# A change to a kernel

A Trainium2 kernel in raw Bass. Each change is traced through the code before it is run; then its result is given, and at the end why.

## The inputs

From the reference program:

~~~python
D_MODEL = 1024
BATCH = 1
SEQ = 512
DEPTH = 1
DEC_BATCH = 1
DEC_SEQ = 256
PAST_LEN = 128
HEAD_DIM = 64
A_Q_HEADS = 8
A_KV_HEADS = 2
A_GROUP = A_Q_HEADS // A_KV_HEADS
B_WINDOWS = (128, 512, 2048)
B_DILATIONS = (1, 4, 16)
B_N_GROUPS = len(B_WINDOWS)
B_HEADS_PER_GROUP = 4
B_HEADS = B_N_GROUPS * B_HEADS_PER_GROUP
D_FF = 4 * D_MODEL
GRID_W = 64
AXIAL_THETA = 10000.0
PARTIAL_THETA = 500000.0
PARTIAL_ROPE_DIM = HEAD_DIM // 4
Q_BLOCK = 128
EPS = 1e-6
A_Q_W = A_Q_HEADS * HEAD_DIM
A_KV_W = A_KV_HEADS * HEAD_DIM
B_W = B_HEADS * HEAD_DIM
B_OUT_W = B_HEADS_PER_GROUP * HEAD_DIM
IN_SPLITS = (A_Q_W, A_KV_W, A_KV_W, B_W, B_W, B_W, D_MODEL, D_MODEL)
IN_W = sum(IN_SPLITS)
kernel_name = "hybrid_axial_gqa_dilated_encoder"
_drawn_inputs = setup_inputs
def setup_inputs(seed: int = 0) -> dict:
    key = jax.random.key(seed)
    ks = jax.random.split(key, 13)
    f32 = jnp.float32
    def w(k, shape, fan_in):
        return jax.random.normal(k, shape, f32) * (fan_in ** -0.5)
    def gain(k, shape):
        return 1.0 + 0.02 * jax.random.normal(k, shape, f32)
    return {
        "x_prompt": jax.random.normal(ks[0], (BATCH, SEQ, D_MODEL), f32),
        "x_sample": jax.random.normal(ks[1], (DEC_BATCH, DEC_SEQ, D_MODEL), f32),
        "w_in": w(ks[2], (DEPTH, D_MODEL, IN_W), D_MODEL),
        "w_a_out": w(ks[3], (DEPTH, A_Q_W, D_MODEL), A_Q_W),
        "w_b_out": w(ks[4], (DEPTH, B_OUT_W, D_MODEL), B_OUT_W),
        "w_out": w(ks[5], (DEPTH, D_MODEL, D_MODEL), D_MODEL),
        "g_mix": gain(ks[6], (DEPTH, D_MODEL)),
        "q_gain": gain(ks[7], (DEPTH, HEAD_DIM)),
        "k_gain": gain(ks[8], (DEPTH, HEAD_DIM)),
        "g_mlp": gain(ks[9], (DEPTH, D_MODEL)),
        "w_up": w(ks[10], (DEPTH, D_MODEL, D_FF), D_MODEL),
        "w_down": w(ks[11], (DEPTH, D_FF, D_MODEL), D_FF),
        "g_final": gain(ks[12], (D_MODEL,)),
    }
def setup_inputs(seed=0):
    import zlib
    import numpy as np
    out = dict(_drawn_inputs(seed))
    spreads = {}
    factors = {'g_mix': 8.0, 'q_gain': 8.0, 'k_gain': 8.0, 'g_mlp': 9.121, 'g_final': 8.251}
    for name, (base, spread) in spreads.items():
        noise = np.random.default_rng([zlib.crc32(name.encode()), seed]).standard_normal(out[name].shape)
        drawn = base * np.exp(spread * noise) if base else spread * noise
        out[name] = __import__('jax').numpy.asarray(drawn.astype(out[name].dtype))
    for name, factor in factors.items():
        out[name] = (out[name] * factor).astype(out[name].dtype)
    return out
~~~

## The kernel

This version passes the check below. Parts that the changes do not touch are left out, as marked.

~~~python
from contextlib import ExitStack
import numpy as np
import concourse.bass as bass
from concourse import mybir
F32 = mybir.dt.float32
F32R = mybir.dt.float32r
ALU = mybir.AluOpType
ACT = mybir.ActivationFunctionType
AX_X = mybir.AxisListType.X
P = 128
D = 1024
KC = D // P
TILES, PROMPT_TILES = 6, 4
TOK = TILES * P
PROMPT, SAMPLE = 512, 256
HALF = TOK // 2
HD = 64
# ... lines 18 to 20 left out
COLS = 512
# ... lines 22 to 30 left out
GW = B_HEADS * HD
STAT_A = TILES * A_HEADS
STAT_B = TILES * B_HEADS
STATS = STAT_A + B_GROUPS * STAT_B
RING_SHIFT = 4
U_A11, U_S1, U_S2, U_S3, U_A22, U_A12, U_S4 = range(7)
U_LO_AT = [U_A12, U_S1, U_S2, U_S3, U_A22, U_A12, U_S4]
U_HI_SLOTS = 4
U_LO_POOL, U_LO_DVE = [U_A11, U_A22, U_S4], [U_S1, U_S2, U_S3, U_A12, U_A12]
U_HI_ORDER = [(U_A11, 0), (U_S1, 0), (U_S2, 0), (U_S3, 0), (U_A22, 0), (U_A12, 0), (U_A12, 1), (U_S4, 0)]
U_SUMS = [(U_S3, 0), (U_S1, 0), (U_S3, 1), (U_S1, 1), (U_S2, 0), (U_S2, 1), (U_S4, 0), (U_S4, 1)]
SQUARES = [(U_A11, 0), (U_A11, 1), ("early A22", 0), (U_A22, 0), ("early A22", 1), (U_A22, 1), (U_S1, 0), (U_S1, 1),
           (U_A12, 0), (U_A12, 1)]
PIECES = [(U_A11, 0), (U_A11, 1), (U_A22, 0), (U_A22, 1), (U_S1, 0), (U_S1, 1), (U_A12, 0), (U_A12, 1)]
UP = [("A11", "B11", "A", True), ("A12", "B21", "E", True), ("S2", "T2", "A", False), ("S1", "T1", "C", True),
      ("S3", "T3", "A", False), ("S4", "B22", "C", False), ("A22", "T4", "A", False)]
DOWN = [("B11", "X", True), ("T1", "Y", True), ("T2", "X", False), ("T3", "X", False), ("T4", "X", False),
        ("B21", "Z", True), ("B22", "Y", False)]
ADDS = [(0, 0), (1, 1), (0, 1), (1, 1), (1, 0), (0, 0), (0, 1)]
DOWN_ORDER = [(r, n) for n in range(5) for r in range(3)] + [(r, n) for r in range(3) for n in (5, 6)]
UP_COUNT, DOWN_COUNT = 2 * len(UP), len(DOWN_ORDER)
W_NAMES = [w for w, _, _, _ in UP] + [w for w, _, _ in DOWN]
# ... lines 53 to 60 stand in the diff
    return DOWN_ORDER.index((r, n)) + 1
def down_end(n):
    return max(down_at(r, n) for r in range(3))
FINISHED = [(3, down_at(0, 4)), (4, down_at(1, 4)), (5, down_at(2, 4)), (0, down_at(0, 6)), (1, down_at(1, 6)),
# ... lines 65 to 85 left out
def attention_units():
# ... lines 87 to 91 left out
    for t in range(PROMPT_TILES):
        lo, hi = max(0, t - 1), min(PROMPT_TILES - 1, t + 1)
        band += [("0", t, [(h, lo, hi - lo + 1)]) for h in range(B_HEADS)]
# ... lines 95 to 102 left out
def make_schedule():
# ... lines 104 to 107 left out
    steps, units, finished, turned, fresh = [], [], set(), set(), []
# ... lines 109 to 181 left out
    def rotated_unit(name, t, rate=0, between=None):
        unit(name, t, TILES, rate, between=between)
        waiting.append((name, t))
# ... lines 185 to 198 left out
    def take_keys():
        pieces[0] += 1
        if keys_left:
            t = keys_left.pop(0)
            steps.append(("take_kva", t))
            waiting.append(("kva", t))
# ... lines 205 to 230 left out
    def attend_or_turn():
# ... lines 232 to 234 left out
        if ("send_stats",) not in steps:
            steps.append(("send_stats",))
        c = next(left, None)
        if c is not None:
            steps.append(("split_a", c))
    for i in range(8):
# ... lines 241 to 243 left out
        if i == 7:
            steps.append(("fetch_stats",))
# ... lines 246 to 252 left out
    behind["gb0", 3].append(("sum_b", 0))
    for i, cs in {0: ["h0", "l0", "h1", "l1"], 1: ["h2", "l2", "h3", "l3"], 2: ["h4", "l4"], 4: ["h5", "l5"],
                  6: ["h6"], 7: ["l6", "h7", "l7"]}.items():
# ... lines 256 to 260 left out
    steps.append(("load_x",))
    for i in range(TILES):
        unit("wo0", i, TILES)
        if i == 3:
            steps.append(("sum_up",))
    steps.append(("load_gain",))
    for i in range(TILES):
        if i == 5:
            steps += [("part", "wo1", 5, 0, 4), ("turn2", 3, 0), ("turn2", 3, 1)]
        unit("wo1", i, TILES)
        steps.append(("norm2", i))
        if i < 4:
            steps += [("hi_up", i), ("norm2_late", i)]
        if i == 4:
# ... lines 275 to 281 stand in the diff
    def __init__(self):
        self.blocks, self.units, self.steps = make_schedule()
        self.chunks = [c for _, chunks in self.blocks for c in chunks]
        self.start, self.index, self.size = {}, {}, {}
        n = 0
        for b, (name, chunks) in enumerate(self.blocks):
            self.start[name], self.index[name], self.size[name] = n, b, len(chunks)
# ... lines 289 to 292 left out
        for s in self.steps:
            if s[0] == "unit":
                self.unit_no[s] = len(self.unit_no)
            elif s[0] in ("turn_qk", "turn_q", "turn_r", "turn_p", "spread", "turn2"):
# ... lines 297 to 299 left out
                elif s[0] not in ("turn_p", "turn_r", "spread", "turn2"):
                    self.split_no[s] = len(self.split_no)
        self.landed, self.landed_total = [], [0] * RING
        for n, c in enumerate(self.chunks):
            self.landed_total[n % RING] += 16 * len(c)
            self.landed.append(self.landed_total[n % RING])
def out_groups(units):
    group, n = [], -1
    for u, (branch, _, _) in enumerate(units):
        n += u % 2 == 0
        group.append(n)
# ... lines 311 to 313 left out
def build(nc, x_prompt, x_sample, w_in, w_a_out, w_b_out, w_out, g_mix, q_gain, k_gain, g_mlp, w_up,
          w_down, g_final, rope_a_tab, rope_b_tab, mask_tab, ident_tab, x_turned, g_turned, y_prompt, y_sample):
    plan = Plan()
    blocks, units, steps = plan.blocks, plan.units, plan.steps
# ... lines 318 to 325 left out
    with ExitStack() as ctx:
# ... lines 327 to 330 left out
        def placed(at, name, shape, dt=F32):
            hold = ExitStack()
            base = (nc.sbuf_base + 31) // 32 * 32
            assert at >= base
            if at > base:
                sb(hold, "under_" + name, [P, (at - base) // 4])
            out = sb(hold, name, shape, dt)
            assert nc.sbuf_base == at + 4 * int(np.prod(shape[1:]))
            hold.close()
            return out
        RING_AT = (nc.sbuf_base + 31) // 32 * 32
# ... lines 342 to 344 left out
        BLOCK, A_BLOCK, U_BLOCK = 1024 * 4, 4 * HALF * 4, 2 * HALF * 4
# ... lines 346 to 348 left out
        w_hi = [placed(RING_AT + j * BLOCK, f"w_hi{j}", [P, 1024], F32R) for j in range(4)]
        w_raw, w_lo = {}, {}
        w_at = [RING_AT + (4 + j) * BLOCK for j in range(4)] + [RING_HI_AT + (4 + j) * BLOCK for j in range(3)]
        for home, at in zip(W_HOMES[7:], w_at):
            w_raw[home] = placed(at, "raw_" + home, [P, 1024])
            w_lo[home] = placed(at, "lo_" + home, [P, 1024], F32R)
        a_hi, a_raw, a_lo = {}, {}, {}
        for j, name in enumerate(ACTS):
            at = RING_HI_AT + j * A_BLOCK if j < 2 else ACT_AT + (j - 2) * A_BLOCK
            a_hi[name] = placed(at, "a_hi_" + name, [P, 4, HALF], F32R)
        gain_mlp = placed(RING_HI_AT + 2 * A_BLOCK, "gain_mlp", [P, D])
        u_hi = [placed(ACT_AT + 5 * A_BLOCK + j * U_BLOCK, f"u_hi{j}", [P, 2, HALF], F32R) for j in range(U_HI_SLOTS)]
# ... lines 361 to 366 stand in the diff
        ring_lo = sb(ctx, "ring_lo", [P, RING, COLS], F32R)
        ring_hi = sb(ctx, "ring_hi", [P, RING, COLS], F32R)
        act_hi = sb(ctx, "act_hi", [P, KC, TOK], F32R)
# ... lines 370 to 379 left out
        rms = sb(ctx, "rms", [P, 2])
        k_ssq = sb(ctx, "k_ssq", [P, TILES * A_KV])
        k_rms = sb(ctx, "k_rms", [P, TILES * A_KV])
# ... lines 383 to 388 stand in the diff
        rope_qc = sb(ctx, "rope_qc", [P, PROMPT_TILES, HD])
        rope_qs = sb(ctx, "rope_qs", [P, PROMPT_TILES, HD])
        rope_kc = sb(ctx, "rope_kc", [P, PROMPT_TILES, HD])
# ... lines 392 to 460 left out
        for j, home in enumerate(W_HOMES[:7]):
# ... lines 462 to 480 left out
        xT_landed = [[sem(f"xT_landed{k}_{half}") for half in range(2)] for k in range(KC)]
# ... lines 482 to 537 left out
        w_summed = sem("w_summed")
        w_cut = sem("w_cut")
        w_ready = sem("w_ready")
# ... lines 541 to 545 left out
        up_done = sem("up_done")
# ... lines 547 to 554 left out
        down_done = sem("down_done")
# ... lines 556 to 567 left out
        def wait_bank(eng, sems, n):
            if n >= 2:
                eng.wait_ge(sems[n % 2], n // 2)
        def tokens_of(name, t):
            if name in ("v12", "qk1", "qk2"):
                return slice(t, PROMPT, 4) if t < PROMPT_TILES else slice(PROMPT + t - 4, TOK, 2)
            return slice(t * P, (t + 1) * P)
# ... lines 575 to 596 left out
        def wait_tok(eng, q):
            if q >= TILES:
                eng.wait_ge(turned, plan.turn_no[("turn_qk",) + rotations[max(q - TOK_BUFS, TILES - 1)]] + 1)
        def piece(k, half):
            return slice(None), k, slice(half * HALF, (half + 1) * HALF)
        def gate_no(name, i):
            return ["ga0", "gb0", "gb1", "ga1"].index(name) * 8 + i
# ... lines 604 to 609 left out
        hi_no = {s: j for j, s in enumerate(s for s in steps if s[0] == "turn2" and s[1] < 3)}
        def w_view(tensor, m):
            return tensor[:, :].rearrange("p (k c) -> p k c", c=2 * P if m < 7 else COLS)
        def wait_used(eng, i, m):
            if m < 7:
# ... lines 615 to 622 stand in the diff
            eng.wait_ge(u_summed, i * len(U_SUMS) + (U_SUMS.index((at, c)) + 1))
        def wait_landed(eng, i, name):
            eng.wait_ge(w_landed[name], i * 16 + 16)
        block = ctx.enter_context(nc.Block())
        @block.sync
        def _(sp):
            def load_chunks(ns):
                for n in ns:
                    if RING <= n < RING + KC:
                        sp.wait_ge(kva_done, TILES)
                    elif n >= RING:
                        sp.wait_ge(unit_done, block_end(plan.owner[n - RING]))
                    for matrix, row, col, width, at, part, rows in plan.chunks[n]:
                        sp.dma_start(ring_whole[part:part + rows, slot_of(n), at:at + width],
                                     matrices[matrix][row:row + rows, col:col + width]).then_inc(landed[n % RING], 16)
            def load_x(t):
                sp.dma_start(x_in[:, t, :], x_rows(t)).then_inc(x_landed[t], 16)
            def load_xT(k):
                for half in range(2):
                    sp.dma_start(xT[piece(k, half)], x_turned[k, :, half * HALF:(half + 1) * HALF])\
                      .then_inc(xT_landed[k][half], 16)
# ... lines 644 to 648 left out
            sp.dma_start(ident[:, :], ident_tab).then_inc(ident_in, 16)
            sp.dma_start(rope_raw[:, :, :, :], rope_a_tab).then_inc(rope_in, 16)
            sp.dma_start(qk_gain[:, 0, :], q_gain[0].partition_broadcast(P)).then_inc(rope_in, 16)
            sp.dma_start(qk_gain[:, 1, :], k_gain[0].partition_broadcast(P)).then_inc(rope_in, 16)
# ... lines 653 to 656 left out
            sp.dma_start(band_mask[:, :], mask_tab[:, 0:3 * P]).then_inc(tables_in, 16)
            sp.dma_start(class_mask[:, :, :],
                         mask_tab[:, 3 * P:].rearrange("p (m c) -> p m c", m=3)).then_inc(tables_in, 16)
            sp.dma_start(rope_b[:, :, :, :], rope_b_tab).then_inc(tables_in, 16)
            load_chunks(range(2 * KC, N_CHUNKS))
            def load_w(i, name):
                k, j = int(name[1]) - 1, int(name[2]) - 1
                if name[0] == "A":
                    src = w_up[j * 4 * P:(j + 1) * 4 * P, bass.ds(i * COLS + k * 2 * P, 2 * P)]
                    dst = w_view(w_raw[name], 0)
                else:
                    src = w_down[bass.ds(i * COLS + k * 2 * P, 2 * P), j * COLS:(j + 1) * COLS]
                    dst = w_view(w_raw[name], 7)
                sp.dma_start(dst, src.rearrange("(k p) c -> p k c", p=P)).then_inc(w_landed[name], 16)
            sp.wait_ge(mixed_done, 16)
            for name in ("A21", "A22", "A11", "A12"):
                load_w(0, name)
            sp.wait_ge(unit_done, N_UNITS)
# ... lines 675 to 682 stand in the diff
                    load_w(i, name)
            sp.wait_ge(up_done, MLP_STEPS * UP_COUNT)
            sp.dma_start(gain_fin[:, :], g_final.partition_broadcast(P)).then_inc(gain_fin_in, 16)
            for n, (t, _) in enumerate(FINISHED[:-1]):
                sp.wait_ge(y_ready, n + 1)
                sp.dma_start(y_rows(t), x2[:, t, :]).then_inc(y_out, 16)
            for j in range(2):
                t, cols = FINISHED[-1][0], slice(j * COLS, (j + 1) * COLS)
                sp.wait_ge(y_ready, TILES + j)
                sp.dma_start(y_rows(t)[:, cols], x2[:, t, cols]).then_inc(y_out, 16)
            sp.wait_ge(y_out, 16 * (TILES + 1))
        @block.gpsimd
        def _(pool):
            def cut_lo(slot):
                pool.tensor_tensor(ring_lo[:, slot, :], ring_whole[:, slot, :], ring_hi[:, slot, :].bitcast(F32),
                                   ALU.subtract).then_inc(lo_cut, 1)
            for s in steps:
                if s[0] == "hi":
                    n = s[1]
                    pool.wait_ge(hi_cut, n + 1)
                    cut_lo(slot_of(n))
                elif s[0] == "mix_lo" and s[1] < 6:
                    c = s[1]
# ... lines 706 to 711 stand in the diff
                if m in (0, 1):
                    wait_summed(pool, i, ("S3", "S4")[m])
                elif m in (7, 8, 9):
                    wait_summed(pool, i, ("T1", "T2", "T4")[m - 7])
                pool.tensor_tensor(w_lo[home][:, :], w_raw[home][:, :], w_hi[W_HI_SLOT[m]][:, :].bitcast(F32),
                                   ALU.subtract).then_inc(w_ready, 1)
            def cut_t(name, n, cols, sums):
                pool.wait_ge(t_cut, n)
                pool.wait_ge(t_summed, sums)
                pool.tensor_tensor(a_lo[name][:, :, cols], a_raw[name][:, :, cols], a_hi[name][:, :, cols].bitcast(F32),
                                   ALU.subtract).then_inc(t_ready_pool, 1)
            def cut_u(i, at):
                pool.wait_ge(u_cut, i * len(U_HI_ORDER) + (U_HI_ORDER.index((at, 0)) + 1))
                pool.tensor_tensor(u_lo[U_LO_AT[at]][:, :, :], u_raw[at][:, :, :],
                                   u_hi[at % U_HI_SLOTS][:, :, :].bitcast(F32), ALU.subtract).then_inc(u_ready_pool, 1)
            def half_step(i):
                for m in (6, 7):
                    cut_w(i, m)
                cut_u(i, U_A11)
                for m in (8, 9, 10):
                    cut_w(i, m)
                cut_u(i, U_A22)
                cut_w(i, 11)
                cut_w(i, 12)
                cut_u(i, U_S4)
                cut_w(i, 13)
            for m in range(4):
                cut_w(0, m)
            cut_t("T2", 1, slice(0, 2 * P), 7)
            cut_t("T2", 3, slice(2 * P, HALF), 11)
            cut_t("T1", 2, slice(0, 2 * P), 11)
            cut_t("T1", 4, slice(2 * P, HALF), 11)
            cut_w(0, 4)
            cut_w(0, 5)
# ... lines 746 to 753 stand in the diff
                cut_w(i, 5)
                half_step(i)
        @block.tensor
        def _(pe):
            def split_product(out, sta, mov, first, last):
                pe.matmul(out, sta[0], mov[0], start=first, stop=False)
                pe.matmul(out, sta[0], mov[1], start=False, stop=False)
                return pe.matmul(out, sta[1], mov[0], start=False, stop=last)
            def ring(slot, cols=slice(0, COLS)):
                return ring_hi[:, slot, cols], ring_lo[:, slot, cols]
            begun = {}
            def unit(name, i, end):
# ... lines 766 to 777 left out
                for k in range(begin, end):
# ... lines 779 to 789 left out
                    else:
                        c, h = i // 2, i % 2
                        hi, lo = {"g": (act_hi, act_lo), "a": (oTa_hi, oTa_lo),
                                  "b": (oTb_hi, oTb_lo)}[name[0] if name[0] == "g" else name[1]]
                        cols = slice(h * HALF, (h + 1) * HALF)
                        last = split_product(out[:, 0:HALF], ring(slot, slice(c * P, (c + 1) * P)),
                                             (hi[:, k, cols], lo[:, k, cols]), k == 0, k == size - 1)
# ... lines 797 to 867 left out
            def pv(u):
# ... lines 869 to 876 left out
                for s in range(len(segs)):
                    k0, nk = segs[s][1:]
                    for j in range(nk):
                        for x in range(2):
                            if branch == "A":
                                v = v_a[:, k0 + j, x * HD:(x + 1) * HD]
                            else:
                                first = int(branch) * GW + units[u - 1 + x][2][s][0] * HD
                                v = v_b[:, k0 + j, first:first + HD]
# ... lines 886 to 891 left out
            def up(i, n, first=False):
                w, b, which, start = UP[n]
                home, hi = W_HOMES[n], W_HI_SLOT[n]
                pe.wait_ge(w_ready, i * W_COUNT + n + 1)
                for c in range(2):
                    if n == 0 and c == 0 and not first:
                        pe.wait_ge(added, i * DOWN_COUNT + (down_at(2, 5) - DOWN_COUNT))
                    if n == 3 and c == 0 and not first:
                        pe.wait_ge(added, i * DOWN_COUNT)
                    if n in (2, 4):
                        pe.wait_ge(up_kept, i * 6 + (n - 2 + c + 1))
                    if n == 5:
# ... lines 904 to 910 stand in the diff
                        pe.matmul(out, whi[:, k, cols], a_lo[b][:, k, :], start=False, stop=False, skip_group_check=True)
                        last = pe.matmul(out, wlo[:, k, cols], a_hi[b][:, k, :], start=False, stop=k == 3,
                                         skip_group_check=True)
                    last.then_inc(up_done, 1)
            def down(i, r, n, first=False):
                w, which, start = DOWN[n]
                home, hi = W_HOMES[7 + n], W_HI_SLOT[7 + n]
                if r == 0:
                    pe.wait_ge(w_ready, i * W_COUNT + (7 + n + 1))
                    if n in U_LO_POOL:
                        pe.wait_ge(u_ready_pool, i * 3 + (U_LO_POOL.index(n) + 1))
                    else:
                        pe.wait_ge(u_ready_dve, i * 5 + (U_LO_DVE.index(n) + (2 if n == U_A12 else 1)))
# ... lines 924 to 927 left out
                if n in (2, 3, 4):
                    pe.wait_ge(added, i * DOWN_COUNT + down_at(r, n - 1 if n > 2 else 0))
                if n == 5 and r == 2:
                    pe.wait_ge(added, i * DOWN_COUNT + down_at(0, 5))
                if n == 6:
                    pe.wait_ge(added, i * DOWN_COUNT + down_at(r, 1))
                out = down_bank[which][r][:, :]
                whi, wlo = w_view(w_hi[hi], 7), w_view(w_lo[home], 7)
                cols = slice(r * P, (r + 1) * P)
                for q in range(2):
                    uhi, ulo = u_hi[n % U_HI_SLOTS][:, q, cols], u_lo[U_LO_AT[n]][:, q, cols]
                    pe.matmul(out, uhi, whi[:, q, :], start=start and q == 0, stop=False, skip_group_check=True)
                    pe.matmul(out, uhi, wlo[:, q, :], start=False, stop=False, skip_group_check=True)
                    last = pe.matmul(out, ulo, whi[:, q, :], start=False, stop=q == 1, skip_group_check=True)
                last.then_inc(down_done, 1)
            for s in steps:
# ... lines 944 to 966 left out
                elif kind == "turn2":
                    n, t, half = plan.turn_no[s], s[1], s[2]
# ... lines 969 to 1003 left out
                elif kind == "up":
                    pe.wait_ge(*free_of(turn_free, plan.turn_no[("turn2", 2, s[1])]))
# ... lines 1006 to 1024 left out
        def _(act):
# ... lines 1026 to 1031 left out
            def cut_w(i, m):
                name, home = W_NAMES[m], W_HOMES[m]
                if name in W_LOADED:
                    wait_landed(act, i, name)
                else:
                    wait_summed(act, i, name)
                act.activation(w_hi[W_HI_SLOT[m]][:, :], w_raw[home][:, :], ACT.Copy).then_inc(w_cut, 1)
            def cut_next(i, m):
                slot = W_HI_SLOT[m]
                wait_used(act, i, max(j for j in range(W_COUNT) if W_HI_SLOT[j] == slot))
                cut_w(i + 1, m)
            def cut_own(i, m):
                slot = W_HI_SLOT[m]
                wait_used(act, i, max(j for j in range(m) if W_HI_SLOT[j] == slot))
                cut_w(i, m)
            def cut_u(i, at):
                hi = u_hi[at % U_HI_SLOTS]
                if at >= U_HI_SLOTS:
                    act.wait_ge(down_done, i * DOWN_COUNT + down_end(at - U_HI_SLOTS))
                if at == U_A11:
                    wait_squared(act, i, U_A11, 1)
                elif at == U_A12:
                    wait_u_sum(act, i, U_S4)
                    for c in range(2):
                        act.activation(hi[:, c, :], up_bank["A"][c][:, 0:HALF], ACT.Copy).then_inc(u_cut, 1)
# ... lines 1057 to 1061 left out
                act.activation(hi[:, :, :], u_raw[at][:, :, :], ACT.Copy).then_inc(u_cut, 1)
            def keep(i, n, c):
                act.wait_ge(up_done, i * UP_COUNT + (2 * n + c + 1))
# ... lines 1065 to 1068 left out
            def square(i, v):
# ... lines 1070 to 1076 left out
                else:
                    act.wait_ge(up_done, i * UP_COUNT + (12 + c + 1))
# ... lines 1079 to 1083 left out
            def cut_t(name, cols, sums):
                act.wait_ge(unit_done, N_UNITS)
                if name == "B22":
                    for t in range(3, TILES):
                        act.wait_ge(*free_of(turn_free, plan.turn_no[("turn2", t, 1)]))
                else:
                    act.wait_ge(t_summed, sums)
                act.activation(a_hi[name][:, :, cols], a_raw[name][:, :, cols], ACT.Copy).then_inc(t_cut, 1)
# ... lines 1092 to 1164 left out
            for s in steps:
# ... lines 1166 to 1170 left out
                elif kind == "x_turned":
                    k, half = s[1], s[2]
                    if k == 0:
                        act.wait_ge(gain_in, 16)
                    act.wait_ge(xT_landed[k][half], 16)
# ... lines 1176 to 1195 left out
                elif kind == "turn_r":
                    n, j = plan.turn_no[s], s[1]
                    first, width = (0, PROMPT) if j == 0 else (PROMPT, SAMPLE)
# ... lines 1199 to 1201 left out
                elif kind == "norm2":
                    t = s[1]
                    act.wait_ge(*free_of(unit_free, plan.unit_no[("unit", "wo1", t)]))
                    if t >= 2:
                        act.wait_ge(turned, plan.turn_no[("turn2", t - 2, 1)] + 1)
                    norm(x2[:, t, :], xn2[:, t % 2, :], t)
                elif kind == "turn2":
                    n, t, half = plan.turn_no[s], s[1], s[2]
# ... lines 1210 to 1212 left out
                    if t < 3:
                        act.activation(a_hi[("B11", "B21")[half]][:, :, cols], src, ACT.Copy).then_inc(turn_hi, 1)
                    else:
                        act.wait_ge(t_summed, 4 * (t - 3) + (1, 4)[half])
                        act.activation(a_raw[("T3", "B22")[half]][:, :, cols], src, ACT.Copy).then_inc(turn_free[n % 2], 1)
# ... lines 1218 to 1287 left out
                elif kind == "mix_hi":
                    c = s[1]
                    act.wait_ge(mixed_done, 2 * c + 2 if c >= 4 else 8)
                    act.wait_ge(unit_done, block_end(plan.index["ga1"]))
                    act.activation(act_hi[:, c, :], mixed[c // 4][:, c % 4, :], ACT.Copy).then_inc(mix_hi, 1)
# ... lines 1293 to 1298 stand in the diff
                elif kind == "load_x":
                    act.wait_ge(mixed_done, 16)
# ... lines 1301 to 1310 stand in the diff
            cut_t("T4", slice(0, HALF), 11)
            up_half(0)
            down_half(0)
# ... lines 1314 to 1322 left out
            for n, (t, adds) in enumerate(FINISHED):
                if n >= 2:
                    act.wait_ge(y_ready, n - 1)
                if n == TILES - 1:
                    for j, total in enumerate((x_eps[:, 0:1], x_ms[:, 0:1])):
                        act.wait_ge(added, DOWN_COUNT * (MLP_STEPS - 1) + adds - 1 + j)
# ... lines 1329 to 1338 left out
                act.wait_ge(added, DOWN_COUNT * (MLP_STEPS - 1) + adds)
                norm(x2[:, t, :], junk[n % 2][:, :], TILES + n)
        @block.vector
        def _(dve):
# ... lines 1343 to 1415 left out
            def scale_gate(name, i):
# ... lines 1417 to 1422 left out
                cols = slice(h * HALF, (h + 1) * HALF)
                dve.tensor_tensor(gate[:, c, cols], unit_ps[n % 2][:, 0:HALF], x_rms_row[:, cols],
                                  ALU.mult).then_inc(unit_free[n % 2], 1)
            def rotate_b(name, t):
# ... lines 1427 to 1438 left out
                                                    .broadcast_to([P, 8, 8]), ALU.mult, ALU.mult)
                link(last)
                link(dve.scalar_tensor_tensor(front, front, rms, cos, ALU.mult, ALU.mult))
# ... lines 1442 to 1463 stand in the diff
                    wait_landed(dve, i, "B12")
                    out = dve.tensor_tensor(w["T1"], w["B12"], w["B11"], ALU.subtract)
                elif name == "T2":
                    wait_landed(dve, i, "B22")
                    wait_summed(dve, i, "T1")
                    out = dve.tensor_tensor(w["T2"], w["B22"], w["T1"], ALU.subtract)
                elif name == "T3":
                    out = dve.tensor_tensor(w["B12"], w["B22"], w["B12"], ALU.subtract)
                else:
                    wait_landed(dve, i, "B21")
                    wait_summed(dve, i, "T2")
                    out = dve.tensor_tensor(w["T4"], w["B21"], w["T2"], ALU.subtract)
                out.then_inc(w_summed, 1)
            def add_up(i, v):
                at, c = PIECES[v]
                a, e, b = (up_bank[x][c][:, 0:HALF] for x in "AEC")
                into = b if at == U_S1 else u_raw[at][:, c, :]
                dve.wait_ge(up_done, i * UP_COUNT + (2 * (1, 4, 5)[v // 2] + c + 1))
                dve.wait_ge(up_kept, i * 6 + ({U_A11: 0, U_A22: 4, U_S1: 2}[at] + c + 1))
                if at == U_A22:
                    dve.tensor_tensor(into, a, into, ALU.add).then_inc(up_added, 1)
                else:
                    dve.tensor_tensor(into, e if at == U_A11 else b, kept[c][:, :], ALU.add).then_inc(up_added, 1)
            def sum_u(i, at, c):
                if at == U_S3:
                    wait_squared(dve, i, U_S1, c)
                    out = dve.tensor_tensor(u_raw[U_S3][:, c, :], u_raw[U_A11][:, c, :], up_bank["C"][c][:, 0:HALF],
                                            ALU.subtract)
# ... lines 1492 to 1494 left out
                elif at == U_S2:
                    wait_u_sum(dve, i, U_S3, c)
                    out = dve.tensor_tensor(u_raw[U_S2][:, c, :], turn_ps[c][:, 0:HALF], u_raw[U_S3][:, c, :], ALU.subtract)
                else:
                    wait_squared(dve, i, U_A12, c)
                    wait_u_sum(dve, i, U_S2, c)
                    out = dve.tensor_tensor(u_raw[U_S4][:, c, :], up_bank["A"][c][:, 0:HALF], u_raw[U_S2][:, c, :],
                                            ALU.subtract)
                out.then_inc(u_summed, 1)
            def cut_u(i, at):
                hi, lo = u_hi[at % U_HI_SLOTS], u_lo[U_LO_AT[at]]
                if at == U_S2:
                    wait_u_sum(dve, i, U_S4)
                dve.wait_ge(u_cut, i * len(U_HI_ORDER) + (U_HI_ORDER.index((at, 0)) + 1))
                if at != U_A12:
                    dve.tensor_tensor(lo[:, :, :], u_raw[at][:, :, :], hi[:, :, :].bitcast(F32),
                                      ALU.subtract).then_inc(u_ready_dve, 1)
                    return
                for c in range(2):
                    dve.wait_ge(u_cut, i * len(U_HI_ORDER) + (U_HI_ORDER.index((at, c)) + 1))
                    dve.tensor_tensor(lo[:, c, :], up_bank["A"][c][:, 0:HALF], hi[:, c, :].bitcast(F32),
                                      ALU.subtract).then_inc(u_ready_dve, 1)
            def cut_t(name, n):
                dve.wait_ge(t_cut, n)
                dve.tensor_tensor(a_lo[name][:, :, :], a_raw[name][:, :, :], a_hi[name][:, :, :].bitcast(F32),
                                  ALU.subtract).then_inc(t_ready_dve, 1)
            def add_down(i, r, n):
                h, j = ADDS[n]
                dve.wait_ge(down_done, i * DOWN_COUNT + down_at(r, n))
# ... lines 1524 to 1540 stand in the diff
                sum_u(i, U_S4, 0)
# ... lines 1542 to 1574 stand in the diff
                ns, width = len(segs), segs[0][2] * P
                col = stat_col(branch, t, segs[0][0])
                cols = neg_max[:, col:col + ns] if branch == "A" else neg_max[:, col:col + 2 * ns - 1:2]
                bank = score_ps[u % 2][:, 0:ns * width]
# ... lines 1579 to 1586 left out
                if branch == "0":
                    first = (segs[0][1] - t + 1) * P
                    shape = [P, ns, width]
                    mask = band_mask[:, first:first + width]
# ... lines 1591 to 1614 left out
            def take_out(u):
# ... lines 1616 to 1628 left out
                else:
                    first, r, stride = (0, t, 4) if t < PROMPT_TILES else (PROMPT, t - PROMPT_TILES, 2)
                    dst = oT_b[:, int(branch), :, first:first + stride * P].rearrange("p c (a r) -> p r c a", r=stride)
# ... lines 1632 to 1634 left out
            for s in steps:
                kind = s[0]
                if kind == "x_turned":
                    k, half = s[1], s[2]
                    if k == 0 and half == 0:
                        dve.wait_ge(gain_in, 16)
                    dve.wait_ge(x_hi, 2 * k + half + 1)
                    dve.scalar_tensor_tensor(act_lo[piece(k, half)], xT[piece(k, half)], g_col[:, k:k + 1],
                                             act_hi[piece(k, half)].bitcast(F32), ALU.mult,
                                             ALU.subtract).then_inc(x_lo, 1)
# ... lines 1645 to 1651 left out
                elif kind == "turn_r" and s[1] == 1:
# ... lines 1653 to 1655 left out
                    for j, (first, r) in enumerate(((0, 4), (PROMPT, 2))):
                        row = x_rms_row[:, first:first + r * P].rearrange("p (a r) -> p r a", r=r)
                        picked = rot_q[:, 0:r * P].rearrange("p (r a) -> p r a", r=r)
                        link(dve.tensor_tensor(picked, row, ident[:, :].unsqueeze(1).broadcast_to([P, r, P]), ALU.mult))
                        dve.tensor_reduce(x_rms_c[:, first // P:first // P + r], picked, AX_X,
                                          ALU.add).then_inc(rms_spread, 1)
                        dve.wait_ge(rms_spread, j + 1)
                elif kind == "take_kva":
                    rotate_k(s[1])
                elif kind == "scale_q":
# ... lines 1666 to 1673 stand in the diff
                    normed(t, xn2[:, t % 2, :], x2[:, t, :], gain_mlp[:, :]).then_inc(xn_ready, 1)
                elif kind == "tables":
                    dve.wait_ge(rope_in, 48)
# ... lines 1677 to 1694 left out
                elif kind == "turn2":
                    n, t, half = plan.turn_no[s], s[1], s[2]
                    src = turn_ps[n % 2][:, :].rearrange("p (c t) -> p c t", c=4)
                    cols = slice(t % 3 * P, (t % 3 + 1) * P)
                    dve.wait_ge(turned, n + 1)
                    if t < 3:
                        name = ("B11", "B21")[half]
                        dve.wait_ge(turn_hi, turn_hi_base + hi_no[s] + 1)
                        dve.tensor_copy(a_raw[("T1", "T4")[half]][:, :, cols], src).then_inc(raw_kept, 1)
                        lo_of_turn(a_hi[name][:, :, cols], a_lo[name][:, :, cols], src).then_inc(turn_free[n % 2], 1)
                        continue
                    t1, t2, t3, t4 = (a_raw[name][:, :, cols] for name in ("T1", "T2", "T3", "T4"))
                    base = 4 * (t - 3)
                    if half == 0:
                        dve.wait_ge(raw_kept, 6)
                        dve.tensor_tensor(t1, src, t1, ALU.subtract).then_inc(t_summed, 1)
                    else:
                        dve.wait_ge(t_summed, base + 1)
                        dve.tensor_tensor(t2, src, t1, ALU.subtract).then_inc(t_summed, 1)
                        dve.wait_ge(t_summed, base + 2)
                        dve.tensor_tensor(t4, t4, t2, ALU.subtract).then_inc(t_summed, 1)
                        dve.wait_ge(*free_of(turn_free, plan.turn_no[("turn2", t, 0)]))
                        dve.tensor_tensor(t3, src, t3, ALU.subtract).then_inc(t_summed, 1)
# ... lines 1718 to 1760 left out
                elif kind == "send_stats":
                    dve.wait_ge(expd, len(units))
                    for j, (src, g) in enumerate(((neg_max, 1), (neg_max, 2), (den, 1), (den, 2))):
                        first = STAT_A + g * STAT_B
# ... lines 1765 to 1771 left out
                elif kind == "spread":
                    n, (c, seq, g) = plan.turn_no[s], s[1:]
                    first, width = (0, PROMPT) if seq == 0 else (PROMPT, SAMPLE)
                    part = oT_b[:, g, c, first:first + width]
# ... lines 1776 to 1784 left out
                elif kind == "combine":
                    dve.wait_ge(stats_back, 16)
                    own = slice(STAT_A, STAT_A + STAT_B)
# ... lines 1788 to 1792 left out
                    for g in range(B_GROUPS):
                        dve.tensor_tensor(e_g[:, g], top, m[g], ALU.subtract).then_inc(diffs, 1)
# ... lines 1795 to 1802 left out
                elif kind == "mix_lo" and s[1] >= 6:
                    c = s[1]
                    dve.wait_ge(mix_hi, mix_order.index(c) + 1)
                    dve.tensor_tensor(act_lo[:, c, :], mixed_1[:, c - 4, :], act_hi[:, c, :].bitcast(F32),
                                      ALU.subtract).then_inc(mix_ready_1, 1)
            def output(n):
                t = FINISHED[n][0]
                dve.wait_ge(gain_fin_in, 16)
                normed(TILES + n, x2[:, t, :], x2[:, t, :], gain_fin[:, :]).then_inc(y_ready, 1)
            tail = [(r, n) for r, n in DOWN_ORDER if n >= 5]
            up_half(0, True)
            down_half(0)
            for r, n in tail:
                add_down(0, r, n)
            with dve.Fori(1, MLP_STEPS - 1) as i:
                up_half(i)
                down_half(i)
                for r, n in tail:
                    add_down(i, r, n)
            up_half(MLP_STEPS - 1)
            down_half(MLP_STEPS - 1, False)
            for r, n in tail:
                add_down(MLP_STEPS - 1, r, n)
                if (r, n) in OUTPUT_AT:
                    output(OUTPUT_AT[r, n])
# ... lines 1828 to 1831 left out
            for j in range(2):
                half = x2[:, t, j * COLS:(j + 1) * COLS]
                dve.scalar_tensor_tensor(half, half, rms[:, n % 2:n % 2 + 1], gain_fin[:, j * COLS:(j + 1) * COLS],
# ... lines 1835 to 1838 left out
def shape_tables():
# ... lines 1840 to 1847 left out
    for p in order:
        ang = rope_angles(p, 16, 500000.0)
        b.append(np.stack([np.concatenate([np.cos(ang), np.cos(ang)], 1),
# ... lines 1851 to 1857 left out
    return {k: np.ascontiguousarray(v, dtype=np.float32) for k, v in out.items()}
# ... lines 1859 to 1862 left out
def kernel(**inputs):
# ... lines 1864 to 1871 left out
    for name in _INS + _TABLES + _TURNED:
        a = np.ascontiguousarray(inputs[name] if name in inputs else tables[name])
        arrays[f"in_{name}"] = a
        args.append(nc.dram_tensor(f"in_{name}", a.shape, mybir.dt.from_np(a.dtype), kind="ExternalInput").ap())
    for name, n in (("y_prompt", PROMPT), ("y_sample", SAMPLE)):
        args.append(nc.dram_tensor(name, (1, n, D), F32, kind="ExternalOutput").ap())
# ... lines 1878 to 1880 left out
~~~

## The check

Each version is built for the chip and then run in the instruction-level simulator with its race detector on. The run must end, and the outputs must be finite and agree with the reference within bounds. A version can fail by a data race, a semaphore race, a deadlock, NaN or inf, wrong values, a read of memory that it has not written, or a refusal by the build. The simulator fills memory that was never written with NaN and refuses most reads of bytes that still belong to an earlier tile.

## Change 1, to the kernel above

~~~diff
--- before.py
+++ after.py
@@ -53,8 +53,8 @@
 W_COUNT = len(W_NAMES)
 W_HOME = {w: w for w in W_NAMES} | {"S3": "A21", "T3": "B12"}
 W_HOMES = [W_HOME[w] for w in W_NAMES]
-W_HI_SLOT = [0, 1, 2, 3, 0, 1, 2, 3, 0, 1, 2, 0, 1, 2]
-W_SUMS = [(w, h) for w in ("S1", "S2", "S3", "S4") for h in range(2)] + [(w, 1) for w in ("T1", "T2", "T3", "T4")]
+W_HI_SLOT = [0, 1, 2, 3, 0, 1, 2, 3, 0, 1, 2, 0, 1, 3]
+W_SUMS = ["S1", "S2", "S3", "S4", "T1", "T2", "T3", "T4"]
 W_LOADED = ["A11", "A12", "A21", "A22", "B11", "B12", "B21", "B22"]
 ACTS = ["B11", "B21", "T1", "T2", "T3", "T4", "B22"]
 def down_at(r, n):
@@ -275,7 +275,8 @@
             steps.append(("norm2_late", i))
         if 2 <= i < 5:
             steps += [("turn2", i - 2, 0), ("turn2", i - 2, 1)]
-    steps += [("turn2", 4, 0), ("norm2_late", 5), ("turn2", 4, 1), ("up", 0), ("turn2", 5, 0), ("turn2", 5, 1), ("up", 1)]
+    steps += [("turn2", 4, 0), ("norm2_late", 5), ("turn2", 4, 1), ("up", 0), ("hi_t", "T2"), ("turn2", 5, 0),
+              ("hi_t", "T1"), ("turn2", 5, 1), ("up", 1)]
     assert state["cut"] == len(owner) and not (branch_a or band or classes)
     return blocks, units, steps
 class Plan:
@@ -361,6 +362,7 @@
         SPARE_AT = ACT_AT + 5 * A_BLOCK + U_HI_SLOTS * U_BLOCK
         assert SPARE_AT + 2 * U_BLOCK <= SMALL_AT
         u_raw, u_lo = [], []
+        w_lo_late = [placed(SPARE_AT, "lo_late_A11", [P, 1024], F32R)]
         for j, at in enumerate((RING_HI_AT + 2 * A_BLOCK, RING_HI_AT + 7 * BLOCK, SPARE_AT, SPARE_AT + U_BLOCK)):
             u_raw.append(placed(at, f"u_raw{j}", [P, 2, HALF]))
             u_lo.append(placed(at, f"u_lo{j}", [P, 2, HALF], F32R))
@@ -383,6 +385,7 @@
         q_scale = sb(ctx, "q_scale", [P, STAT_A])
         XN_AT = (nc.sbuf_base + 31) // 32 * 32
         xn2 = placed(XN_AT, "xn2", [P, 2, D])
+        w_lo_late.append(placed(XN_AT + U_BLOCK, "lo_late_A12", [P, 1024], F32R))
         for j in range(3):
             u_raw.append(placed(XN_AT + j * U_BLOCK, f"u_raw{4 + j}", [P, 2, HALF]))
             u_lo.append(placed(XN_AT + j * U_BLOCK, f"u_lo{4 + j}", [P, 2, HALF], F32R))
@@ -615,8 +618,8 @@
                 eng.wait_ge(up_done, i * UP_COUNT + 2 * (m + 1))
             else:
                 eng.wait_ge(down_done, i * DOWN_COUNT + down_end(m - 7))
-        def wait_summed(eng, i, name, half=1):
-            eng.wait_ge(w_summed, i * len(W_SUMS) + (W_SUMS.index((name, half)) + 1))
+        def wait_summed(eng, i, name):
+            eng.wait_ge(w_summed, i * len(W_SUMS) + (W_SUMS.index(name) + 1))
         def wait_squared(eng, i, at, c):
             eng.wait_ge(u_squared, i * len(SQUARES) + (SQUARES.index((at, c)) + 1))
         def wait_u_sum(eng, i, at, c=1):
@@ -675,8 +678,9 @@
             for name in ("B11", "B12", "B22", "B21"):
                 load_w(0, name)
             with sp.Fori(1, MLP_STEPS) as i:
-                for name in ("A11", "A12", "A21", "A22"):
+                for name, last in (("A11", "S3"), ("A12", "S4"), ("A21", "S3"), ("A22", "S1")):
                     sp.wait_ge(up_done, i * UP_COUNT + (2 * (W_HOMES.index(name) + 1) - UP_COUNT))
+                    sp.wait_ge(w_summed, i * len(W_SUMS) + (W_SUMS.index(last) + 1 - len(W_SUMS)))
                     load_w(i, name)
                 for name in ("B11", "B12", "B21", "B22"):
                     sp.wait_ge(down_done, i * DOWN_COUNT + (down_end(W_HOMES.index(name) - 7) - DOWN_COUNT))
@@ -706,6 +710,12 @@
                     pool.wait_ge(mix_hi, mix_order.index(c) + 1)
                     pool.tensor_tensor(act_lo[:, c, :], mixed[c // 4][:, c % 4, :], act_hi[:, c, :].bitcast(F32),
                                        ALU.subtract).then_inc(mix_ready_0, 1)
+            def cut_late(i, m):
+                home = W_HOMES[m]
+                pool.wait_ge(w_cut, i * W_COUNT + m + 1)
+                pool.wait_ge(down_done, i * DOWN_COUNT + ((down_end(U_S3), DOWN_COUNT)[m] - DOWN_COUNT))
+                pool.tensor_tensor(w_lo_late[m][:, :], w_raw[home][:, :], w_hi[W_HI_SLOT[m]][:, :].bitcast(F32),
+                                   ALU.subtract).then_inc(w_ready, 1)
             def cut_w(i, m):
                 home = W_HOMES[m]
                 pool.wait_ge(w_cut, i * W_COUNT + m + 1)
@@ -746,8 +756,8 @@
             cut_t("T4", 7, slice(0, HALF), 11)
             half_step(0)
             with pool.Fori(1, MLP_STEPS) as i:
-                cut_w(i, 0)
-                cut_w(i, 1)
+                cut_late(i, 0)
+                cut_late(i, 1)
                 cut_w(i, 2)
                 cut_w(i, 3)
                 cut_w(i, 4)
@@ -904,7 +914,7 @@
                         pe.wait_ge(up_added, i * 6 + (2 + c + 1))
                     out = up_bank[which][c][:, 0:HALF]
                     cols = slice(c * P, (c + 1) * P)
-                    whi, wlo = w_view(w_hi[hi], n), w_view(w_lo[home], n)
+                    whi, wlo = w_view(w_hi[hi], n), w_view(w_lo[home] if first or n > 1 else w_lo_late[n], n)
                     for k in range(4):
                         pe.matmul(out, whi[:, k, cols], a_hi[b][:, k, :], start=start and k == 0, stop=False,
                                   skip_group_check=True)
@@ -1293,6 +1303,8 @@
                 elif kind == "hi_up":
                     act.wait_ge(unit_done, block_end(plan.index["wo0"]))
                     cut_w(0, s[1])
+                elif kind == "hi_t":
+                    cut_t(s[1], slice(0, 2 * P), {"T1": 5, "T2": 6}[s[1]])
                 elif kind == "load_gain":
                     act.wait_ge(unit_done, block_end(plan.index["wo0"]))
                     act.dma_start(gain_mlp[:, :], g_mlp[0].partition_broadcast(P)).then_inc(mlp_gains_in, 16)
@@ -1301,10 +1313,8 @@
                     for t in range(TILES):
                         act.dma_start(x2[:, t, :], x_rows(t)).then_inc(x2_landed[t], 16)
             keep(0, 0, 0)
-            cut_t("T2", slice(0, 2 * P), 6)
+            cut_t("T2", slice(2 * P, HALF), 10)
             keep(0, 0, 1)
-            cut_t("T1", slice(0, 2 * P), 5)
-            cut_t("T2", slice(2 * P, HALF), 10)
             cut_t("T1", slice(2 * P, HALF), 9)
             cut_t("T3", slice(0, HALF), 12)
             cut_t("B22", slice(0, HALF), 0)
@@ -1442,22 +1452,21 @@
                 wait_tok(dve, q)
                 dve.tensor_tensor(tok[:, q % TOK_BUFS, :].rearrange("p (h d) -> p h d", d=HD)[:, :, 0:16], front, other,
                                   ALU.add).then_inc(unit_free[n % 2], 1)
-            def sum_w(i, name, half=None):
-                cols = slice(0, 1024) if half is None else slice(half * 512, (half + 1) * 512)
-                w = {n: tensor[:, cols] for n, tensor in w_raw.items()}
+            def sum_w(i, name):
+                w = {n: tensor[:, :] for n, tensor in w_raw.items()}
                 if name == "S1":
                     wait_landed(dve, i, "A21")
                     wait_landed(dve, i, "A22")
                     out = dve.tensor_tensor(w["S1"], w["A21"], w["A22"], ALU.add)
                 elif name == "S2":
                     wait_landed(dve, i, "A11")
-                    wait_summed(dve, i, "S1", half)
+                    wait_summed(dve, i, "S1")
                     out = dve.tensor_tensor(w["S2"], w["S1"], w["A11"], ALU.subtract)
                 elif name == "S3":
                     out = dve.tensor_tensor(w["A21"], w["A11"], w["A21"], ALU.subtract)
                 elif name == "S4":
                     wait_landed(dve, i, "A12")
-                    wait_summed(dve, i, "S2", half)
+                    wait_summed(dve, i, "S2")
                     out = dve.tensor_tensor(w["S4"], w["A12"], w["S2"], ALU.subtract)
                 elif name == "T1":
                     wait_landed(dve, i, "B11")
@@ -1524,17 +1533,23 @@
                 part = x2[:, 3 * h + r, j * COLS:(j + 1) * COLS]
                 dve.tensor_tensor(part, part, down_bank[DOWN[n][1]][r][:, :], ALU.add).then_inc(added, 1)
             def up_half(i, first=False):
+                if not first:
+                    sum_w(i, "S3")
+                    sum_w(i, "S4")
                 add_up(i, 0)
                 add_up(i, 1)
                 if first:
                     cut_t("T3", 5)
                     cut_t("B22", 6)
-                for name in ("T1", "T2"):
+                    add_up(i, 2)
+                    add_up(i, 3)
+                for name in ("T1", "T2", "T3", "T4"):
                     sum_w(i, name)
-                for name in ("T3", "T4"):
-                    sum_w(i, name)
-                for v in range(2, 6):
-                    add_up(i, v)
+                if not first:
+                    add_up(i, 2)
+                    add_up(i, 3)
+                add_up(i, 4)
+                add_up(i, 5)
                 for at, c in U_SUMS[:6]:
                     sum_u(i, at, c)
                 cut_u(i, U_S1)
@@ -1542,33 +1557,21 @@
                 sum_u(i, U_S4, 1)
                 cut_u(i, U_S2)
             def down_half(i, more=True):
-                def sum_next(name, half):
-                    if more:
-                        sum_w(i + 1, name, half)
                 for r in range(3):
                     add_down(i, r, 0)
                 cut_u(i, U_S3)
-                add_down(i, 0, 1)
-                sum_next("S1", 0)
-                add_down(i, 1, 1)
-                sum_next("S1", 1)
-                add_down(i, 2, 1)
-                add_down(i, 0, 2)
-                sum_next("S2", 0)
-                add_down(i, 1, 2)
-                sum_next("S2", 1)
-                add_down(i, 2, 2)
+                for r in range(3):
+                    add_down(i, r, 1)
+                for r in range(3):
+                    add_down(i, r, 2)
                 cut_u(i, U_A12)
-                add_down(i, 0, 3)
-                sum_next("S3", 0)
-                add_down(i, 1, 3)
-                sum_next("S3", 1)
-                add_down(i, 2, 3)
-                add_down(i, 0, 4)
-                sum_next("S4", 0)
-                add_down(i, 1, 4)
-                sum_next("S4", 1)
-                add_down(i, 2, 4)
+                for r in range(3):
+                    add_down(i, r, 3)
+                if more:
+                    sum_w(i + 1, "S1")
+                    sum_w(i + 1, "S2")
+                for r in range(3):
+                    add_down(i, r, 4)
             def maxima(u):
                 branch, t, segs = units[u]
                 dve.wait_ge(scored, (u // 2 + 1) * 2)
@@ -1666,8 +1669,7 @@
                     scale_queries()
                 elif kind == "sum_up":
                     for name in ("S1", "S2", "S3", "S4"):
-                        for half in range(2):
-                            sum_w(0, name, half)
+                        sum_w(0, name)
                 elif kind == "norm2_late":
                     t = s[1]
                     dve.wait_ge(mlp_gains_in, 16)
~~~

### Trace

1. The hunks, in order.
   - `W_HI_SLOT[13]` goes from 2 to 3. `W_SUMS` shrinks from 12 entries to 8 (one `w_summed` increment per sum).
   - The schedule gains `("hi_t","T2")` and `("hi_t","T1")`.
   - `w_lo_late[0]` is placed at `SPARE_AT` and `w_lo_late[1]` at `XN_AT + U_BLOCK`, each 4096 bytes per partition.
   - `wait_summed` loses its half index.
   - SP weight loads wait on `w_summed` too.
   - Pool gains `cut_late` for m = 0, 1 in the loop.
   - PE reads `w_lo_late[n]` for n ≤ 1 unless `first`.
   - ACT gets `hi_t`, and its tail of `cut_t` calls shrinks.
   - DVE sums whole blocks, moves S3 and S4 of step i to the head of `up_half(i)`, keeps S1 and S2 in `down_half(i-1)`, and reorders `add_up` around T1..T4.

2. Slot table. The order of m is A11, A12, S2, S1, S3, S4, A22, B11, T1, T2, T3, T4, B21, B22. The slots are now 0,1,2,3,0,1,2,3,0,1,2,0,1,3. `cut_own` of m=13 waits for the last earlier user of slot 3, which is m=7. `cut_next` of m=3 takes the maximum, m=13, and waits for `down_end(6)`. `cut_next` of m=2 now waits only for m=10, the new last user of slot 2. Both maxima are computed from the table, so the w_hi reuse is guarded. The ACT order of these calls is left out.

3. Counting of `w_summed`. Step 0 gives S1..S4 in `sum_up` and T1..T4 in `up_half(0)`, so 8. `down_half(0)` gives S1 (9) and S2 (10) of step 1; `up_half(1)` gives S3 (11), S4 (12), then T1..T4 (13..16). `wait_summed(1,"S4")` asks for 8+4 = 12. In the last step `more=False` stops at 8·`MLP_STEPS`. The counts agree.

4. SP loads. At i=1, A11 waits for `up_done` 2 and `w_summed` 8+3-8 = 3. A12 waits for 4, A21 for 3, A22 for 1. These are step i-1's sums, already issued without needing step i's loads, so there is no cycle. For i=2 the S3 target is 11, given at the head of `up_half(1)`. The S3 read of raw A11 is thus ordered before the reload.

5. Space under `w_lo_late[0]`. `U_BLOCK` = 2·384·4 = 3072 bytes, so 4096 bytes cover u slot 2 and 1024 bytes of slot 3. The readers are down n=2 and n=3, and `cut_late(i,0)` waits for `down_end(U_S3)`, n=3, of step i-1. Fresh writes of those slots come from `sum_u`, after squares that follow later `up` products. This closes.

6. Space under `w_lo_late[1]`. It spans XN+3072 to XN+7168, inside the 8192 bytes of `xn2`, and covers u slots 5 and 6. `U_LO_AT[U_A11]` is slot 5, written by `cut_u(i, U_A11)` after `wait_squared(act, i, U_A11, 1)`; the E bank product n=1 is waited for in `add_up`. Release is `down_done` ≥ i·`DOWN_COUNT`, so all of step i-1. This closes too. Whether the step-0 calls pass `first` for n=1 is on lines left out.

7. The `hi_t` steps. Pool expects `t_cut` 1 = T2 front, 2 = T1 front, 3 = T2 back, 4 = T1 back. ACT now issues T2 front, T1 front, then T2 back, T1 back. Same order. `t_summed` 6 and 5 come from turn2 of t=4, placed before `("up",0)`. No cycle appears.

8. DVE order in `up_half(i)`. `sum_w(i,"S3")` writes home A21 in place from A11 and A21, both landed before S1 and S2 were formed. S4 writes home S4, whose previous low part was read by `up(i-1,5)`, long observed. The operands are SBUF fp32, legal for VectorE.

9. Who overwrites the inputs of the moved S3 and S4? S4 reads `w["S2"]`, raw S2. Pool's `cut_w(i, 2)` writes `w_lo["S2"]`. For homes 7 to 13 raw and low share one address (`placed(at, "raw_"...)`, `placed(at, "lo_"...)`). The placement of the first seven is left out past its `for` line, but the old waits of `cut_w` for m=0 and 1 on S3 and S4 make sense only if low A11 and low A12 overwrite the raw blocks those sums read, and the new separate `w_lo_late` blocks point the same way. So `w_lo["S2"]` lies on raw S2.

10. Is Pool's write of low S2 ordered after DVE's S4 read? In the old loop `cut_w(i,1)` carried `wait_summed(pool, i, "S4")`, and m=2 came after it on Pool. In the new loop `cut_late(i,0)` and `cut_late(i,1)` wait only for `w_cut` and `down_done`. `cut_w(i,2)` waits for `w_cut` ≥ 14i+3, and its branch `if m in (0, 1)` does not apply. The ACT cut of m=2 waits by `wait_summed(act, i, "S2")`, target 8i+2, not 8i+4. The printed path holds no wait on S4.

11. Could `down_done` imply it? At i=1, Pool passes `cut_late(1,1)` once all `DOWN_COUNT` (21) products of step 0 are done. DVE, after the same count, still has the last `add_down(0,2,6)`, then S3, then S4, each over 1024 fp32. Pool has one or two 1024-element subtractions before the write of low S2. Nothing holds Pool back for DVE: PE cannot supply an edge either, since `up(1,2)` comes after this write's `w_ready`. The same arrangement recurs in a middle step and in the last one. Architecture — The Big Picture in the Trainium skill states that engines run in parallel and are ordered only through semaphores, so this write and that read are unordered.

12. The other inputs. Raw S1 is read by S2 only, and ACT's m=2 cut waits for S2 before m=3 is reached. Raw A11 and A12 are now untouched by their low parts, so S3 and S4 are safe there. Home A21 is cut at m=4, whose ACT cut waits for S3; home S4 at m=5 waits for S4. Only raw S2 lost its guard, together with the two waits that left the loop.

13. Weighing. Counts, slots, late blocks and `hi_t` order close. The unguarded pair is Pool's in-place write of low S2 against DVE's read of raw S2 in S4, from step 1 on, with no semaphore path between them. A race detector would meet it in the first loop trip; wrong sums would only follow from it. The forecast is a data race, with the unseen ACT order and the placement of S2 as the remaining doubt.

Verdict before the run: it fails with a data race (chance of passing: 7 in 100).

### Result

The version failed with a data race.

~~~text
RaceCondition: Single-core race (core 0)
WRITE(lo_S2) without proper synchronization with prior op READ(raw_S2) which is DVE instruction #703, but this WRITE is only synchronized with DVE instructions through #696.
Prior Instruction I-8502 : DVE TensorTensor wait:S[w_summed]>=R[DVE_tmp_8499] out=[dt.float32@raw_S4_set:[[1024, 128], [1, 1024]]] in=[dt.float32@raw_A12_set:[[1024, 128], [1, 1024]], dt.float32@raw_S2_set:[[1024, 128], [1, 1024]]] op=AluOpType.subtract  update:S[w_summed]++1
Current Instruction I-739 :  PL TensorTensor wait:S[w_cut]>=R[Pool_tmp_736] out=[dt.float32r@lo_S2_set:[[1024, 128], [1, 1024]]] in=[dt.float32@raw_S2_set:[[1024, 128], [1, 1024]], dt.float32@w_hi2_set:[[1024, 128], [1, 1024]]] op=AluOpType.subtract  update:S[w_ready]++1
~~~

## Trying a fix

Steps 9 to 11 found it: the Pool write of `lo_S2` (I-739) is `cut_w(i, 2)`, and DVE #703, the `raw_S2` read (I-8502), is S4; the write is ordered only through DVE #696. Pool needs S4's `w_summed` count at m=2.

~~~diff
--- before.py
+++ after.py
@@ -720,6 +720,6 @@
                 home = W_HOMES[m]
                 pool.wait_ge(w_cut, i * W_COUNT + m + 1)
-                if m in (0, 1):
-                    wait_summed(pool, i, ("S3", "S4")[m])
+                if m in (0, 1, 2):
+                    wait_summed(pool, i, ("S3", "S4", "S4")[m])
                 elif m in (7, 8, 9):
                     wait_summed(pool, i, ("T1", "T2", "T4")[m - 7])
~~~

Pool's write of low S2 now waits for `w_summed` 8i+4, which S4 raises after its read. S4 needs the loaded A12 and the sum S2, and no later product of step i, so no cycle appears; step 0 already has this count. The late blocks and the T sums recount cleanly. The left-out ACT order around the changed slots 2 and 3 remains the main risk of a second fault. Chance of passing: 82 in 100.

The patched version passed the check.

The run confirms that the added wait orders the reported pair and that no second fault shows in the check; the patched version was not run on a chip. The patch cures the fault. It takes from Pool no cut that was safe, since low S2 lies over the raw S2 that S4 still has to read, and it keeps the late blocks and the moved sums. In step 0 the wait is redundant. The left-out ACT order held in this run.

## Why change 1 failed

The deciding rule comes from the Trainium skill's big-picture page: engines are ordered only by semaphores, and unsynchronised access to the same memory is a real hazard. Before the change, the S4 wait in `cut_w(i, 1)` also covered every later write on in-order Pool; `cut_late` does not carry it. The move of S4 counts too: in `down_half(i-1)` S4 came before `add_down(i-1, 0, 5)`, whose `added` count PE awaits before the product r=2, n=5, so the `down_done` wait of `cut_late(i, 1)` would have covered it there. A chip could compute S4 from low parts; the version was not run on one.

The trace in hindsight. The forecast was right, by the real cause. Steps 9 to 11 decided it, and they hold. Recounted, the `w_summed` totals, the 3072-byte blocks, the 21 products and the `t_cut` order hold too.

Step 9 inferred the shared address of raw and low S2, whose placement is left out; the message settles it. Steps 2 and 12 leaned on the unprinted order of ACT's cuts, and step 6 left open whether the step-0 calls pass `first`. The race report settles neither, but the patched version leaves those lines alone and passes the check. The trace named no second fault, and the run of the patched version showed none.

To carry over. When a wait is dropped, as where a cut is redirected to a new buffer, check whether later reads or writes on the same in-order engine relied on that wait, especially an in-place write over an input of a sum moved later in the same change.
